# A change to a kernel

A Trainium2 kernel in Tile for eight cores. Each change is traced through the code before it is run; then its result is given, and at the end why.

## The inputs

From the reference program:

~~~python
D_MODEL = 1024
BATCH = 1
SEQ = 512
DEPTH = 2
CHUNK = 64
N_A_LAYERS = DEPTH // 2
N_B_LAYERS = DEPTH - N_A_LAYERS
EPS = 1e-6
MA_HEADS = 8
MA_QK = 64
MA_V = D_MODEL // MA_HEADS
MA_CONV = 4
MA_QK_COLS = 2 * MA_HEADS * MA_QK
MA_PROJ = MA_QK_COLS + 2 * D_MODEL + 2 * MA_HEADS
SB_HEADS = 16
SB_DIM = D_MODEL // SB_HEADS
SB_BLOCK = 128
PEER_HEADS = 8
PEER_NKEYS = 128
PEER_EXPERTS = PEER_NKEYS * PEER_NKEYS
PEER_QDIM = 256
PEER_TOPK = 16
PEER_BLOCK = 128
kernel_name = 'hybrid_mlstm_stickbreaking_peer'
_drawn_inputs = setup_float32
def setup_float32(seed: int = 0) -> dict:
    key = jax.random.key(0)
    ks = jax.random.split(key, 24)
    f32 = jnp.float32
    d = D_MODEL
    def nrm(k, shape, scale):
        return jax.random.normal(k, shape, f32) * scale
    def gain(k, shape):
        return 1.0 + 0.02 * jax.random.normal(k, shape, f32)
    if_base = jnp.concatenate([jnp.zeros((MA_HEADS,), f32), jnp.linspace(3.0, 6.0, MA_HEADS, dtype=f32)])
    return {
        'x': nrm(ks[0], (BATCH, SEQ, d), 1.0),
        'c': nrm(ks[1], (BATCH, d), 1.0),
        'ada_w': nrm(ks[2], (DEPTH, d, 6 * d), 0.5 * d ** -0.5),
        'ada_b': nrm(ks[3], (DEPTH, 6 * d), 0.01),
        'norm_mix_g': gain(ks[4], (DEPTH, d)),
        'norm_ffn_g': gain(ks[5], (DEPTH, d)),
        'ma_w_in': nrm(ks[6], (N_A_LAYERS, d, MA_PROJ), d ** -0.5),
        'ma_conv_w': nrm(ks[7], (N_A_LAYERS, MA_CONV, MA_QK_COLS), MA_CONV ** -0.5),
        'ma_b_if': if_base + nrm(ks[8], (N_A_LAYERS, 2 * MA_HEADS), 0.1),
        'ma_hnorm_g': gain(ks[9], (N_A_LAYERS, MA_HEADS, MA_V)),
        'ma_w_out': nrm(ks[10], (N_A_LAYERS, d, d), d ** -0.5),
        'kv_ada_w': nrm(ks[11], (d, 2 * d), 0.5 * d ** -0.5),
        'kv_ada_b': nrm(ks[12], (2 * d,), 0.01),
        'kv_norm_g': gain(ks[13], (d,)),
        'kv_w': nrm(ks[14], (d, 2 * d), d ** -0.5),
        'k_norm_g': gain(ks[15], (SB_DIM,)),
        'sb_w_q': nrm(ks[16], (N_B_LAYERS, d, d), d ** -0.5),
        'sb_q_norm_g': gain(ks[17], (N_B_LAYERS, SB_DIM)),
        'sb_w_out': nrm(ks[18], (N_B_LAYERS, d, d), d ** -0.5),
        'peer_w_q': nrm(ks[19], (DEPTH, d, PEER_HEADS * PEER_QDIM), d ** -0.5),
        'peer_sub_keys': nrm(ks[20], (DEPTH, 2, PEER_NKEYS, PEER_QDIM // 2), (PEER_QDIM // 2) ** -0.5),
        'peer_u': nrm(ks[21], (DEPTH, PEER_EXPERTS, d), d ** -0.5),
        'peer_v': nrm(ks[22], (DEPTH, PEER_EXPERTS, d), PEER_HEADS ** -0.5),
    }
def setup_float32(seed=0):
    import zlib
    import numpy as np
    out = dict(_drawn_inputs(seed))
    spreads = {}
    factors = {'ada_b': 3.67,
     'norm_mix_g': 7.136,
     'norm_ffn_g': 4.581,
     'ma_hnorm_g': 8.0,
     'kv_ada_b': 8.0,
     'kv_norm_g': 8.0,
     'k_norm_g': 8.0,
     'sb_q_norm_g': 8.0}
    for name, (base, spread) in spreads.items():
        noise = np.random.default_rng([zlib.crc32(name.encode()), seed]).standard_normal(out[name].shape)
        drawn = base * np.exp(spread * noise) if base else spread * noise
        out[name] = __import__('jax').numpy.asarray(drawn.astype(out[name].dtype))
    for name, factor in factors.items():
        out[name] = (out[name] * factor).astype(out[name].dtype)
    return out
def setup_inputs():
    return {k: jnp.asarray(v).astype(jnp.bfloat16) for k, v in setup_float32(0).items()}
~~~

## The kernel

This version passes the check below. Parts that the changes do not touch are left out, as marked.

~~~python
from concourse import mybir, bass
from concourse.kernels.custom_comms.mesh import (
    tile_mesh_allgather_device,
    tile_mesh_alltoall_device,
    tile_mesh_reducescatter_device,
)
DEBUG = False
RG = [list(range(8))]
BF = mybir.dt.bfloat16
F16 = mybir.dt.float16
F32 = mybir.dt.float32
I32 = mybir.dt.int32
# ... lines 13 to 16 left out
LNEXP = "natural_log_exp_and_others"
# ... lines 18 to 30 left out
def kernel(tc, ins, outs):
    nc = tc.nc
    pid = nc.partition_id()
    V, S, T, P = nc.vector, nc.scalar, nc.tensor, nc.gpsimd
# ... lines 35 to 40 left out
    DI = mybir.DependencyInfo
    NOSYNC = DI(mybir.DependencyClass.NoSync, mybir.DependencyReason.DATA)
    SYNC = DI(mybir.DependencyClass.Sync, mybir.DependencyReason.DATA)
    tabs = {"pre": None, "cur": []}
    def use_set(name):
        p = S.preload_act_table_set(name)
        for i in tabs["cur"]:
            tc.add_manual_dep(p.ins, i.ins.name, NOSYNC, reason="table set order")
        if tabs["pre"] is not None:
            tc.add_manual_dep(p.ins, tabs["pre"].ins.name, NOSYNC, reason="table set order")
        tabs["pre"], tabs["cur"] = p, []
    def tact(*a, **k):
        i = S.activation(*a, **k)
# ... lines 54 to 59 stand in the diff
        if len(chain) >= 4:
            tc.add_manual_dep(i.ins, chain[-4].ins.name, SYNC, reason="prefetch depth")
        chain.append(i)
        return i
    with ExitStack() as top:
        const = top.enter_context(tc.sbuf_pool(name="const", bufs=1))
        big = top.enter_context(tc.sbuf_pool(name="big", bufs=1))
        bv = top.enter_context(tc.sbuf_pool(name="bv", bufs=1))
# ... lines 68 to 70 left out
        def bank(name, tag, dt=F32, shape=(128, 512)):
            return (ps4 if tag == "mm" else ps).tile(list(shape), dt, name=name, tag=tag)
        stc = const.tile([8, 128], BF, name="stc")
        ld(out=stc[:], in_=ins["c"][0].rearrange("(k p) -> k p", p=128))
        st = const.tile([128, 128], BF, name="st")
        V.memset(st[:], 0.0)
        ld(out=st[0:12, :], in_=ins["ada_b"][:, :].rearrange("l (b p) -> (l b) p", p=128))
        aw = big.tile([128, 8, 2048], BF, name="aw", tag="wq")
        for k in range(0, 8, 4):
            ld(out=aw[:, k : k + 4, 0:768], in_=ins["ada_w"][0].rearrange("(k p) e -> p k e", p=128)[:, k : k + 4, :])
        use_set(LNEXP)
# ... lines 82 to 87 stand in the diff
        ldp(out=st[64:68, 64:128], in_=ins["ma_conv_w"][0][:, bass.ds(pid * 64 + 512, 64)])
        bif = const.tile([1, 16], BF, name="bif")
        ldp(out=bif[:], in_=ins["ma_b_if"][:, :])
        ldp(out=st[12:14, :], in_=ins["kv_ada_b"][:].rearrange("(b p) -> b p", p=128))
        ldp(out=st[32:48, :], in_=ins["norm_ffn_g"][:, :].rearrange("l (b p) -> (l b) p", p=128))
        ldp(out=st[48:56, :], in_=ins["kv_norm_g"][:].rearrange("(b p) -> b p", p=128))
# ... lines 94 to 103 stand in the diff
        V.tensor_copy(out=pair[64:128, 0:64], in_=idf[64:128, 64:128])
        onesf = const.tile([128, 128], F32, name="onesf")
        V.memset(onesf[:], 1.0)
        one_row = onesf[0:1, :]
        one16 = const.tile([1, 512], F16, name="one16")
        V.memset(one16[:], 1.0)
        headones = const.tile([128, 128], BF, name="headones")
# ... lines 111 to 133 left out
        cols = const.tile([128, 128], F32, name="cols")
        adaG = [const.tile([128, 8, 6], F32, name="adaG0"), const.tile([128, 48], F32, name="adaG1")]
        adaK = const.tile([128, 16], F32, name="adaK")
        cs2 = const.tile([128, 8, 2], F16, name="cs2")
        a1k = const.tile([128, 8], F32, name="a1k")
        adaG1 = const.tile([128, 8, 8], F32, name="adaGx")
        kTs = const.tile([128, 2, 2, 128], BF, name="kTs")
        wout = big.tile([128, 8, 1024], BF, name="wout", tag="wout")
        uT = big.tile([128, 8, 2048], BF, name="uT", tag="uT")
# ... lines 143 to 172 stand in the diff
            np_ = ssq.shape[0]
            tact(r[:], ssq, ACT.Ln, bias=epsc[0:np_, :], scale=1.0 / n)
            tact(r[:], r[:], ACT.Exp, scale=-0.5)
            return r
        def bcast_row(pool, vec, name, tag):
            vb = pool.tile([128, 4, 2, 64], F32, name="vb" + name, tag="vb")
            V.tensor_copy(out=vb[:], in_=vec.rearrange("p (n k) -> p k n", n=2).unsqueeze(3).to_broadcast([128, 4, 2, 64]))
            pr = bank("pr" + name, "u")
# ... lines 181 to 185 left out
        def own_norm_T(pool, name):
            junk = pool.tile([128, 512], F32, name="junk" + name, tag="X0")
            ssq = pool.tile([128, 1], F32, name="ssq" + name, tag="ssq")
            S.activation(junk[:], x_own[:], ACT.Square, accum_out=ssq[:])
            pss = bank("pss" + name, "u", F32, (128, 1))
            T.matmul(pss[:], lhsT=pair[:], rhs=ssq[:], start=True, stop=True)
            r = pool.tile([128, 1], F32, name="rs" + name)
            V.tensor_scalar(r[:], pss[:], 1.0 / 1024.0, EPS, ALU.mult, ALU.add)
            P.tensor_tensor(r[:], r[:], nhalf[:], ALU.pow)
            xn = pool.tile([128, 512], F32, name="xn" + name, tag="X1")
# ... lines 196 to 208 stand in the diff
        def v_load(L):
            t = bv.tile([128, 16, 1024], BF, name="vv", tag="vv")
            vs = ins["peer_v"][L].rearrange("(i j) d -> j i d", j=128)
            for i in range(16):
                bulk(out=t[:, i : i + 1, :], in_=vs[:, i : i + 1, :])
            return t
        with tc.sbuf_pool(name="m0", bufs=1) as m0:
            xnat = m0.tile([128, 4, 1024], BF, name="xnat")
# ... lines 217 to 222 left out
            wg16 = m0.tile([128, 8, 16], BF, name="wg16")
# ... lines 224 to 226 left out
            hng = m0.tile([128, 128], BF, name="hng")
            ld(out=hng[:], in_=ins["ma_hnorm_g"][0].to_broadcast([128, 128]))
            xob = m0.tile([128, 512], BF, name="xob")
            for n in range(2):
                ld(out=xob[64 * n : 64 * n + 64, :], in_=ins["x"][0][bass.ds(pid * 64, 64), n * 512 : (n + 1) * 512])
# ... lines 232 to 238 stand in the diff
            pcc = bank("pcc", "u", BF, (128, 8))
            T.transpose(pcc[:], stc[:], idb[0:8, 0:8])
# ... lines 241 to 252 stand in the diff
            V.tensor_copy(out=abc[:], in_=pcb[:])
            a0 = ada_cols(aw, 6, abc, "0")
            tile_mesh_allgather_device(tc, adaG[0][:], a0[:], "R p f -> S p R f", replica_groups=RG)
            A0 = adaG[0][:].rearrange("p r b -> p (r b)")
            pc = bank("pc", "t", BF, (128, 128))
            T.transpose(pc[:], st[:], idb[:])
            V.tensor_copy(out=cols[:], in_=pc[:])
            xT = m0.tile([128, 8, 512], BF, name="xT")
            ssq = m0.tile([128, 4], F32, name="ssq0")
# ... lines 262 to 275 stand in the diff
            tact(lnm[:], ssq[:], ACT.Ln, bias=epsc[:], scale=1.0 / 1024.0)
            tact(rs0[:], lnm[:], ACT.Exp, scale=-0.5)
# ... lines 278 to 293 stand in the diff
            V.tensor_copy(out=sh16[:], in_=A0[:, 0:8])
            wgf = m0.tile([128, 8, 2], F32, name="wgf")
# ... lines 296 to 301 left out
            V.tensor_mul(out=wgx[:], in0=wgf[:], in1=gs[:].unsqueeze(2).to_broadcast([128, 8, 2]))
            wg4 = m0.tile([128, 8, 4], F16, name="wg4")
            V.tensor_copy(out=wg4[:, :, 0:2], in_=wgx[:])
# ... lines 305 to 311 stand in the diff
            brow = m0.tile([1, 384], F16, name="brow")
            def shift_row(c0, c1, name):
                pb = bank(name, "u", F32, (1, c1 - c0))
                for k in range(8):
                    T.matmul(pb[:], lhsT=sh16[:, k : k + 1], rhs=w4[:, k, c0:c1], start=k == 0, stop=k == 7)
                S.copy(out=brow[:, c0:c1], in_=pb[:])
            shift_row(0, 128, "pbq")
            pgb = bank("pgb", "u", F32, (1, 2))
# ... lines 320 to 323 left out
            pg = bank("pg", "t", F32, (128, 4, 4))
            for a in range(4):
                for k in range(8):
                    T.matmul(pg[:, a, :], lhsT=xT[:, k, a * 128 : (a + 1) * 128], rhs=wg4[:, k, :], start=k == 0, stop=k == 7)
# ... lines 328 to 336 stand in the diff
            gt = m0.tile([128, 4, 2], F32, name="gt")
            V.tensor_add(out=gt[:], in0=g4[:, :, 0:2], in1=g4[:, :, 2:4])
            V.tensor_add(out=gt[:], in0=gt[:], in1=pgB[:].unsqueeze(1).to_broadcast([128, 4, 2]))
            ft = gt[:, :, 1]
            fe = m0.tile([128, 4], F32, name="fe")
            S.activation(fe[:], ft, ACT.Abs)
            tact(fe[:], fe[:], ACT.Exp, scale=-1.0)
            tact(fe[:], fe[:], ACT.Ln, bias=1.0)
# ... lines 345 to 382 left out
            ce = m0.tile([128, 512], F32, name="ce", tag="ce")
# ... lines 384 to 390 left out
            V.tensor_mul(out=kT[:], in0=cv[64:128, :], in1=ce[64:128, :])
# ... lines 392 to 396 left out
            for a2 in range(2):
                pv = bank("pv", "mm", F32, (128, 2, 256))
                for j in range(2):
# ... lines 400 to 406 stand in the diff
            tact(so[:], so[:], ACT.Ln, bias=1.0)
            tact(so[:], so[:], ACT.Exp, scale=-1.0)
            P.tensor_mul(out=so[:], in0=so[:], in1=hng[:].unsqueeze(1).to_broadcast([128, 4, 128]))
# ... lines 410 to 416 stand in the diff
                pS = bank("pS", "mm")
                T.matmul(pS[:, 0:w], lhsT=kT[:, a * 128 : (a + 1) * 128], rhs=qT[:, a * 128 : 512], start=True, stop=True)
                W = m0.tile([128, w], F16, name="W%d" % a)
                V.scalar_tensor_tensor(W[:], pS[:, 0:w], 1.0 / 128.0, D[:], ALU.mult, ALU.mult)
                Ws.append(W)
            yT = m0.tile([128, 8, 64], F16, name="yT")
            pns = [bank("pn", "mm", F32, (128, 2, 129)) for _ in range(2)]
# ... lines 424 to 426 left out
            for j in range(2):
# ... lines 428 to 435 left out
                for i in range(2):
                    jk2 = m0.tile([128, 128], F32, name="jk2", tag="jk2")
                    S.activation(jk2[:], pn[:, i, 0:128], ACT.Square, scale=rec[:, i : i + 1], accum_out=sq[:, i : i + 1])
                tact(sq[:], sq[:], ACT.Ln, bias=epsc[:], scale=1.0 / 128.0)
                tact(sq[:], sq[:], ACT.Exp, scale=-0.5)
                V.tensor_mul(out=rec[:], in0=rec[:], in1=sq[:])
                pyT = bank("pyT", "t", F16, (128, 256))
                for i in range(2):
# ... lines 444 to 454 stand in the diff
            dbg("x0a", x_own[:])
            for L in range(2):
                pk = bank("pk", "u", BF, (128, 2, 128))
# ... lines 458 to 478 stand in the diff
                kT = kTs[:, L]
                gs2 = p.tile([128, 8], F32, name="gs2")
# ... lines 481 to 490 stand in the diff
                with tc.manual_schedule(engines={mybir.EngineType.PE, mybir.EngineType.Activation}):
                    qT = p.tile([128, 16, 64], F16, name="qTp", tag="X2")
                    pSs = [bank("pSp", "t", F32, (128, 4, 128)) for _ in range(2)]
                    pqs = [bank("pqp", "mm", F32, (128, 8, 64)) for _ in range(2)]
                    for hh in range(2):
                        for b in range(8):
                            blk = hh * 8 + b
                            for k in range(8):
                                T.matmul(pqs[hh][:, b, :], lhsT=wq[:, k, blk * 128 : (blk + 1) * 128], rhs=h2[:, k, :], start=k == 0, stop=k == 7)
                    S.copy(out=qT[:, 0:8], in_=pqs[0][:])
                    V.tensor_copy(out=qT[:, 8:12], in_=pqs[1][:, 0:4])
                    S.copy(out=qT[:, 12:16], in_=pqs[1][:, 4:8])
                    for hh in range(2):
# ... lines 504 to 510 stand in the diff
                            pa = bank("pact", "mm", F32, (128, 512))
# ... lines 512 to 525 stand in the diff
                    for g in range(2):
                        V.scalar_tensor_tensor(sp[:, 4 * g : 4 * g + 4].bitcast(I32), pSs[g][:].bitcast(I32), -128, iota_i[:].unsqueeze(1).to_broadcast([128, 4, 128]), ALU.bitwise_and, ALU.bitwise_or)
# ... lines 528 to 533 left out
                    V.tensor_add(out=cand[:, :, 0:64].rearrange("p c (a b) -> p c a b", b=16), in0=v4[:, :, 0, 0:4].unsqueeze(3).to_broadcast([128, 4, 4, 16]), in1=v4[:, :, 1, :].unsqueeze(2).to_broadcast([128, 4, 4, 16]))
# ... lines 535 to 551 left out
                    V.tensor_copy(out=ah[:].rearrange("p s (k c) -> p s k c", c=4), in_=ai[:])
                    cat = p.tile([128, 3, 64], F16, name="cat")
# ... lines 554 to 560 stand in the diff
                        oh4 = oh[:].rearrange("p a (k c) -> p a k c", c=4)
                        V.tensor_mul(out=oh4, in0=oh4, in1=ih[:, s].unsqueeze(2).to_broadcast([128, 16, 16, 4]))
# ... lines 563 to 566 left out
                    V.tensor_scalar(e1[:], d[:], -1.0, 1.0, ALU.mult, ALU.add)
                    V.reciprocal(e1[:], e1[:])
                    V.scalar_tensor_tensor(d[:], d[:], 1.0, e1[:], ALU.add, ALU.mult)
# ... lines 570 to 578 left out
                    sc = p.tile([128, 3, 64], F16, name="scT")
                    V.tensor_copy(out=sc[:], in_=pc[:])
                    Gr, Gss, Gpair = [], {}, []
                    def gates(g):
                        pc_, q2 = g // 2, g % 2
                        if not q2:
                            Gss[pc_] = p.tile([128, 8, 16, 16], F16, name="Gs", tag="Gs%d" % (pc_ % 2))
                        Gs = Gss[pc_]
                        ts = slice(g * 8, g * 8 + 8)
                        Aq = p.tile([128, 128, 8], F16, name="Aq", tag="X%d" % (2 * q2))
                        Bq = p.tile([128, 128, 8], F16, name="Bq", tag="X%d" % (2 * q2 + 1))
                        V.tensor_tensor(Aq[:], iota8[:], sc[:, 0, ts].unsqueeze(1).to_broadcast([128, 128, 8]), ALU.is_equal)
                        (P if q2 else V).tensor_mul(out=Aq[:], in0=Aq[:], in1=sc[:, 2, ts].unsqueeze(1).to_broadcast([128, 128, 8]))
                        V.tensor_tensor(Bq[:], iota8[:], sc[:, 1, ts].unsqueeze(1).to_broadcast([128, 128, 8]), ALU.is_equal)
                        for q in range(2):
                            pG = bank("pG", "t", F32, (128, 4, 128))
                            for tt in range(4):
                                T.matmul(pG[:, tt, :], lhsT=Bq[:, :, q * 4 + tt], rhs=Aq[:, :, q * 4 + tt], start=True, stop=True)
                            o = (q2 * 2 + q) * 4
                            S.copy(out=Gs[:].rearrange("p d i t -> p t (d i)")[:, o : o + 4, :], in_=pG[:])
                        if q2:
                            if pc_ % 2 == 0:
                                Gpair.append(p.tile([128, 2, 8, 16, 16], F16, name="Gr%d" % pc_, tag="Gr%d" % pc_))
# ... lines 602 to 615 stand in the diff
                    W = act[:, :, k]
                    for i0 in range(0, 16, 4):
                        V.tensor_mul(out=W[:, i0 : i0 + 4], in0=W[:, i0 : i0 + 4], in1=Gr[k].rearrange("p r i t -> p i r t")[:, i0 : i0 + 4])
                D = p.tile([128, 512], F16, name="D")
                for k in range(4):
                    W = act[:, :, k]
# ... lines 622 to 636 stand in the diff
            nxt["wout"] = big.tile([128, 8, 1024], BF, name="wout_1", tag="wout")
# ... lines 638 to 644 stand in the diff
        def tail0(p, k, D):
# ... lines 646 to 652 stand in the diff
            gk = m1.tile([128, 8], F32, name="gk")
            V.scalar_tensor_tensor(gk[:], adaK[:, 8:16], 1.0, cols[:, 48:56], ALU.add, ALU.mult)
            shq = m1.tile([128, 8], F16, name="shq")
            V.tensor_copy(out=shq[:], in_=A[1][:, 0:8])
            shk = m1.tile([128, 8], F16, name="shk")
            V.tensor_copy(out=shk[:], in_=adaK[:, 0:8])
            pT = own_norm_T(m1, "m1")
            xh = m1.tile([128, 8, 64], F16, name="xh")
            V.tensor_copy(out=xh[:].rearrange("p (n k) t -> p n k t", n=2), in_=pT)
            xG = m1.tile([128, 8, 8, 64], F16, name="xG")
            tile_mesh_allgather_device(tc, xG[:].rearrange("p r k t -> p r (k t)"), xh[:].rearrange("p k t -> p (k t)"), "R p f -> S p R f", replica_groups=RG)
            ws1 = m1.tile([128, 8, 384], F16, name="ws1")
            for k in range(8):
                V.tensor_scalar(ws1[:, k, 0:128], wq1[:, k, :], gq[:, k : k + 1], None, ALU.mult)
                S.activation(ws1[:, k, 128:384], wkv[:, k, :], ACT.Copy, scale=gk[:, k : k + 1])
            pb1 = bank("pb1", "u", F32, (1, 384))
# ... lines 669 to 672 left out
            brow1 = m1.tile([1, 384], F16, name="brow1")
            S.copy(out=brow1[:], in_=pb1[:])
# ... lines 675 to 692 stand in the diff
                pp = proj_T(j, "pqk")
                sq = m1.tile([128, 512], BF, name="sq%d" % j)
                S.activation(sq[:], pp[:], ACT.Square)
                pss = bank("pss1", "t")
                T.matmul(pss[:], lhsT=headones[:], rhs=sq[:], start=True, stop=True)
                rs = m1.tile([128, 512], F32, name="rsq%d" % j)
                tact(rs[:], pss[:], ACT.Ln, bias=epsc[:], scale=1.0 / 64.0)
                tact(rs[:], rs[:], ACT.Exp, scale=-0.5)
# ... lines 701 to 704 left out
            pv = proj_T(2, "pv1")
            vT = m1.tile([128, 512], F16, name="vT")
            V.tensor_copy(out=vT[:], in_=pv[:])
            pvt = bank("pvt", "u", F16, (128, 4, 128))
            for a in range(4):
                T.transpose(pvt[:, a, :], vT[:, a * 128 : (a + 1) * 128], idh[:])
            vn = m1.tile([128, 4, 128], F16, name="vn")
            V.tensor_copy(out=vn[:], in_=pvt[:])
# ... lines 713 to 724 stand in the diff
                    Lm = m1.tile([128, w], F16, name="Lm%d_%d" % (a, h))
                    V.tensor_mul(out=Lm[:, 0:128], in0=sp[:, 0:128], in1=strict01[:])
                    if a < 3:
                        V.tensor_copy(out=Lm[:, 128:w], in_=sp[:, 128:w])
                    sps[a, h], Ls[a, h] = sp, Lm
# ... lines 730 to 736 stand in the diff
                    for b in range(a, 4):
                        T.matmul(pb[:, (b - a) * 128 : w], lhsT=negtri[:] if b == a else negones[:], rhs=Ls[b, h][:], start=False, stop=b == 3)
                    sp = sps[a, h]
                    V.tensor_sub(out=sp[:], in0=pb[:, 0:w], in1=sp[:])
# ... lines 741 to 766 stand in the diff
~~~

## The check

Each version is built for the chip and then run in the instruction-level simulator with its race detector on. The run must end, and the outputs must be finite and agree with the reference within bounds. A version can fail by a data race, a semaphore race, a deadlock, NaN or inf, wrong values, a read of memory that it has not written, or a refusal by the build. The simulator fills memory that was never written with NaN and refuses most reads of bytes that still belong to an earlier tile. Tile gives a tile its slot at its first write; tiles of one tag take their slots in the order in which the code first writes them, while other ready work may be reordered; a deadlock over slots is found when the kernel is built.

## Change 1, to the kernel above

~~~diff
--- before.py
+++ after.py
@@ -54,6 +54,10 @@
         tc.add_manual_dep(i.ins, tabs["pre"].ins.name, NOSYNC, reason="table set order")
         tabs["cur"].append(i)
         return i
+    def behind(i, j):
+        tc.add_manual_dep(i.ins, j.ins.name, NOSYNC, reason="issue order")
+        return i
+    last, nxt = {}, {}
     chain = []
     def bulk(out, in_):
         i = ld(out=out, in_=in_)
@@ -82,6 +86,10 @@
         idf = const.tile([128, 128], F32, name="idf")
         P.memset(idf[:], 0.0)
         P.affine_select(out=idf[:], in_=idf[:], compare_op=ALU.not_equal, fill=1.0, base=0, pattern=[[-1, 128]], channel_multiplier=1)
+        idb = const.tile([128, 128], BF, name="idb")
+        V.tensor_copy(out=idb[:], in_=idf[:])
+        idh = const.tile([128, 128], F16, name="idh")
+        V.tensor_copy(out=idh[:], in_=idf[:])
         ldp = nc.gpsimd.dma_start
         ldp(out=st[16:32, :], in_=ins["norm_mix_g"][:, :].rearrange("l (b p) -> (l b) p", p=128))
         ldp(out=st[64:68, 0:64], in_=ins["ma_conv_w"][0][:, bass.ds(pid * 64, 64)])
@@ -94,10 +102,11 @@
         for h in range(2):
             ldp(out=st[80:81, 64 * h : 64 * h + 64], in_=ins["sb_q_norm_g"][:, :])
             ldp(out=st[81:82, 64 * h : 64 * h + 64], in_=ins["k_norm_g"][:].unsqueeze(0))
-        idb = const.tile([128, 128], BF, name="idb")
-        V.tensor_copy(out=idb[:], in_=idf[:])
-        idh = const.tile([128, 128], F16, name="idh")
-        V.tensor_copy(out=idh[:], in_=idf[:])
+        warm = const.tile([128, 512], BF, name="warm")
+        V.memset(warm[:], 0.5)
+        for _ in range(14):
+            pw = bank("pw", "u")
+            T.matmul(pw[:], lhsT=warm[:, 0:128], rhs=warm[:], start=True, stop=True)
         pair = const.tile([128, 128], F32, name="pair")
         V.tensor_copy(out=pair[:], in_=idf[:])
         V.tensor_copy(out=pair[0:64, 64:128], in_=idf[0:64, 0:64])
@@ -143,30 +152,32 @@
         wkv = big.tile([128, 8, 256], BF, name="wkv")
         wq1 = big.tile([128, 8, 128], BF, name="wq1")
         x_own = res.tile([128, 512], F32, name="x_own")
-        def u_load(L, pool, tag):
-            t = pool.tile([128, 16, 1024], BF, name="un%d" % L, tag=tag)
-            for e in range(0, 16):
+        def u_load(L, t, es):
+            for e in es:
                 bulk(out=t[:, e, :], in_=ins["peer_u"][L][e * 128 : (e + 1) * 128, :])
-            return t
         def u_transpose(un, uT, es, after=None, eng=lambda e: V if e % 2 else S):
             for e in es:
                 pt = bank("ptu", "u", BF, (128, 8, 128))
                 for k in range(8):
                     t = T.transpose(pt[:, k, :], un[:, e, k * 128 : (k + 1) * 128], idb[:])
                     if after is not None:
-                        tc.add_manual_dep(t.ins, after.ins.name, NOSYNC, reason="issue order")
+                        behind(t, after)
+                last["ut"] = t
                 if eng(e) is V:
                     V.tensor_copy(out=uT[:, :, e * 128 : (e + 1) * 128], in_=pt[:])
                 else:
                     S.copy(out=uT[:, :, e * 128 : (e + 1) * 128], in_=pt[:])
-        def ada_cols(wt, nb, bias, name):
+        def ada_cols(wt, nb, bias, name, after=None):
             pa = bank("pa" + name, "u", F32, (128, nb, 2))
             for b in range(nb):
                 for k in range(8):
-                    T.matmul(pa[:, b, :], lhsT=wt[:, k, b * 128 : (b + 1) * 128], rhs=cs2[:, k, :], start=k == 0, stop=k == 7)
+                    m = T.matmul(pa[:, b, :], lhsT=wt[:, k, b * 128 : (b + 1) * 128], rhs=cs2[:, k, :], start=k == 0, stop=k == 7)
+                    if after is not None:
+                        behind(m, after)
             o = const.tile([128, nb], F32, name="ada_o" + name)
             V.tensor_add(out=o[:], in0=pa[:, :, 0], in1=bias[:, 0:nb])
-            V.tensor_add(out=o[:], in0=o[:], in1=pa[:, :, 1])
+            last["ada"] = V.tensor_add(out=o[:], in0=o[:], in1=pa[:, :, 1])
+            last["pa"] = m
             return o
         def rstd_of(pool, ssq, n, name):
             r = pool.tile(list(ssq.shape), F32, name=name)
@@ -196,13 +207,13 @@
             V.tensor_scalar(xn[:], x_own[:], r[:], None, ALU.mult)
             pt = bank("pT" + name, "mm", F32, (128, 4, 2, 64))
             for k in range(4):
-                T.transpose(pt[:, k].rearrange("p n t -> p (n t)"), xn[:, k * 128 : (k + 1) * 128], idf[:])
+                last["pT"] = T.transpose(pt[:, k].rearrange("p n t -> p (n t)"), xn[:, k * 128 : (k + 1) * 128], idf[:])
             return pt[:].rearrange("p k n t -> p n k t")
         def out_proj_residual(pool, yA, w, g, name):
             py = bank("py" + name, "mm")
             for k in range(8):
                 for n in range(2):
-                    T.matmul(py[64 * n : 64 * n + 64, :], lhsT=yA[:, k, :], rhs=w[:, k, n * 512 : (n + 1) * 512], start=k == 0, stop=k == 7)
+                    last["py"] = T.matmul(py[64 * n : 64 * n + 64, :], lhsT=yA[:, k, :], rhs=w[:, k, n * 512 : (n + 1) * 512], start=k == 0, stop=k == 7)
             tmp = pool.tile([128, 512], F32, name="tmp" + name, tag="X3")
             V.tensor_mul(out=tmp[:], in0=py[:], in1=g[:])
             V.tensor_add(out=x_own[:], in0=x_own[:], in1=tmp[:])
@@ -232,7 +243,8 @@
             kn = m0.tile([128, 2, 2, 128], BF, name="kn")
             for L in range(2):
                 ld(out=kn[:, L], in_=ins["peer_sub_keys"][L].rearrange("s n k -> n s k"))
-            un0 = u_load(0, bv, "vv")
+            un0 = bv.tile([128, 16, 1024], BF, name="un0", tag="vv")
+            u_load(0, un0, range(8))
             wo0 = ins["ma_w_out"][0].rearrange("(k p) e -> p k e", p=128)
             for k in range(8):
                 bulk(out=wout[:, k : k + 1, :], in_=wo0[:, k : k + 1, :])
@@ -241,12 +253,12 @@
             ccol = m0.tile([128, 8], F32, name="ccol")
             V.tensor_copy(out=ccol[:], in_=pcc[:])
             sc = m0.tile([128, 8], F32, name="sc")
-            tact(sc[:], ccol[:], ACT.Exp, scale=-1.0)
+            i_sc = tact(sc[:], ccol[:], ACT.Exp, scale=-1.0)
             V.tensor_scalar(sc[:], sc[:], 1.0, None, ALU.add)
             V.reciprocal(sc[:], sc[:])
             V.tensor_mul(out=sc[:], in0=sc[:], in1=ccol[:])
             V.tensor_copy(out=cs2[:, :, 0], in_=sc[:])
-            V.tensor_sub(out=cs2[:, :, 1], in0=sc[:], in1=cs2[:, :, 0])
+            i_cs = V.tensor_sub(out=cs2[:, :, 1], in0=sc[:], in1=cs2[:, :, 0])
             pcb = bank("pcb", "u", BF, (128, 12))
             T.transpose(pcb[:], st[0:12, :], idb[0:12, 0:12])
             abc = m0.tile([128, 12], F32, name="abc")
@@ -262,14 +274,14 @@
             for a in range(4):
                 pt = bank("px", "mm", BF, (128, 8, 128))
                 for k in range(8):
-                    T.transpose(pt[:, k, :], xnat[:, a, k * 128 : (k + 1) * 128], idb[:])
-                jk = m0.tile([128, 1024], F32, name="jk", tag="jk")
+                    behind(T.transpose(pt[:, k, :], xnat[:, a, k * 128 : (k + 1) * 128], idb[:]), last["pa"])
+                jk = m0.tile([128, 1024], F32, name="jk", tag="jk%d" % (a % 2))
                 if a % 2:
-                    S.copy(out=xT[:, :, a * 128 : (a + 1) * 128], in_=pt[:])
-                    V.scalar_tensor_tensor(jk[:], xnat[:, a, :], 1.0, xnat[:, a, :], ALU.mult, ALU.mult, accum_out=ssq[:, a : a + 1])
+                    behind(S.copy(out=xT[:, :, a * 128 : (a + 1) * 128], in_=pt[:]), i_sc)
+                    behind(V.scalar_tensor_tensor(jk[:], xnat[:, a, :], 1.0, xnat[:, a, :], ALU.mult, ALU.mult, accum_out=ssq[:, a : a + 1]), last["ada"])
                 else:
-                    V.tensor_copy(out=xT[:, :, a * 128 : (a + 1) * 128], in_=pt[:])
-                    S.activation(jk[:], xnat[:, a, :], ACT.Square, accum_out=ssq[:, a : a + 1])
+                    behind(V.tensor_copy(out=xT[:, :, a * 128 : (a + 1) * 128], in_=pt[:]), last["ada"])
+                    behind(S.activation(jk[:], xnat[:, a, :], ACT.Square, accum_out=ssq[:, a : a + 1]), i_sc)
             rs0 = m0.tile([128, 4], F32, name="rs0")
             inv0 = m0.tile([128, 4], F32, name="inv0")
             lnm = m0.tile([128, 4], F32, name="lnm")
@@ -278,16 +290,6 @@
             tact(inv0[:], lnm[:], ACT.Exp, scale=0.5)
             nrs = m0.tile([128, 4], F32, name="nrs")
             V.tensor_scalar(nrs[:], rs0[:], -1.0, None, ALU.mult)
-            prow = bank("prow", "u", F32, (1, 512))
-            pR = bank("pR", "u")
-            for a in range(4):
-                T.matmul(prow[:, a * 128 : (a + 1) * 128], lhsT=inv0[:, a : a + 1], rhs=idf[:], start=True, stop=True)
-            for a in range(4):
-                T.matmul(pR[:, a * 128 : (a + 1) * 128], lhsT=rs0[:, a : a + 1].to_broadcast([128, 128]), rhs=idf[:], start=True, stop=True)
-            invrow = m0.tile([1, 512], F16, name="invrow")
-            S.copy(out=invrow[:], in_=prow[:])
-            Rb = m0.tile([128, 512], F32, name="Rb")
-            S.copy(out=Rb[:], in_=pR[:])
             gs = m0.tile([128, 8], F32, name="gs")
             V.scalar_tensor_tensor(gs[:], A0[:, 8:16], 1.0, cols[:, 16:24], ALU.add, ALU.mult)
             sh16 = m0.tile([128, 8], F16, name="sh16")
@@ -305,7 +307,7 @@
             V.tensor_sub(out=wg4[:, :, 2:4], in0=wgx[:], in1=wg4[:, :, 0:2])
             w4s = m0.tile([128, 8, 384], F16, name="w4s")
             for k in range(8):
-                if k % 3 == 2:
+                if k in (1, 4, 7):
                     S.activation(w4s[:, k, :], w4[:, k, :], ACT.Copy, scale=gs[:, k : k + 1])
                 else:
                     V.tensor_scalar(w4s[:, k, :], w4[:, k, :], gs[:, k : k + 1], None, ALU.mult)
@@ -328,9 +330,19 @@
             pgB = bank("pgB", "u", F32, (128, 2))
             T.matmul(pgB[:], lhsT=one_row, rhs=gbr[:], start=True, stop=True)
             pq = bank("pq", "mm")
-            T.matmul(pq[:], lhsT=brow[:, 0:128], rhs=invrow[:], start=True, stop=False)
-            for k in range(8):
-                last_pq = T.matmul(pq[:], lhsT=w4s[:, k, 0:128], rhs=xT[:, k, :], start=False, stop=k == 7)
+            for k in range(8):
+                T.matmul(pq[:], lhsT=w4s[:, k, 0:128], rhs=xT[:, k, :], start=k == 0, stop=False)
+            prow = bank("prow", "u", F32, (1, 512))
+            pR = bank("pR", "u")
+            for a in range(4):
+                T.matmul(prow[:, a * 128 : (a + 1) * 128], lhsT=inv0[:, a : a + 1], rhs=idf[:], start=True, stop=True)
+            for a in range(4):
+                T.matmul(pR[:, a * 128 : (a + 1) * 128], lhsT=rs0[:, a : a + 1].to_broadcast([128, 128]), rhs=idf[:], start=True, stop=True)
+            invrow = m0.tile([1, 512], F16, name="invrow")
+            S.copy(out=invrow[:], in_=prow[:])
+            Rb = m0.tile([128, 512], F32, name="Rb")
+            S.copy(out=Rb[:], in_=pR[:])
+            T.matmul(pq[:], lhsT=brow[:, 0:128], rhs=invrow[:], start=False, stop=True)
             shift_row(128, 384, "pbv")
             g4 = m0.tile([128, 4, 4], F32, name="g4")
             V.tensor_mul(out=g4[:], in0=pg[:], in1=rs0[:].unsqueeze(2).to_broadcast([128, 4, 4]))
@@ -400,7 +412,7 @@
                     a = 2 * a2 + j
                     T.matmul(pv[:, j, :], lhsT=invrow[:, a * 128 : (a + 1) * 128], rhs=brow[:, 128:384], start=True, stop=False)
                     for k in range(8):
-                        T.matmul(pv[:, j, :], lhsT=xT[:, k, a * 128 : (a + 1) * 128], rhs=w4s[:, k, 128:384], start=False, stop=k == 7)
+                        last["pv"] = T.matmul(pv[:, j, :], lhsT=xT[:, k, a * 128 : (a + 1) * 128], rhs=w4s[:, k, 128:384], start=False, stop=k == 7)
                     V.tensor_scalar(v1[:, a, 0:128], pv[:, j, 0:128], rs0[:, a : a + 1], None, ALU.mult)
                     V.tensor_scalar(so[:, a, :], pv[:, j, 128:256], nrs[:, a : a + 1], 44.0, ALU.mult, ALU.min)
             tact(so[:], so[:], ACT.Exp)
@@ -410,7 +422,7 @@
             Ws = []
             for a in range(4):
                 w = 512 - a * 128
-                D = m0.tile([128, w], F32, name="D%d" % a, tag=["jk", "ce", "D2", "D3"][a])
+                D = m0.tile([128, w], F32, name="D%d" % a, tag=["jk0", "jk1", "D2", "D3"][a])
                 tact(D[:, 0:128], dg[:, a, :], ACT.Exp, bias=gcol[:, a : a + 1], scale=-1.0)
                 if a < 3:
                     tact(D[:, 128:w], Mb[:, (a + 1) * 128 :], ACT.Exp, bias=gcol[:, a : a + 1], scale=-1.0)
@@ -444,11 +456,13 @@
                     b = 2 * j + i
                     yb = m0.tile([128, 128], F16, name="yb%d" % b)
                     V.scalar_tensor_tensor(yb[:], pn[:, i, 0:128], rec[:, i : i + 1], so[:, b, :], ALU.mult, ALU.mult)
-                    T.transpose(pyT[:, i * 128 : (i + 1) * 128], yb[:], idh[:])
+                    last["pyT"] = T.transpose(pyT[:, i * 128 : (i + 1) * 128], yb[:], idh[:])
                 V.tensor_copy(out=yT[:, 4 * j : 4 * j + 4].rearrange("p r t -> p (r t)"), in_=pyT[:])
             dbg("yT", yT[:])
             yA = m0.tile([128, 8, 64], F16, name="yA")
             tile_mesh_alltoall_device(tc, yA[:], yT[:], replica_groups=RG)
+            u_transpose(un0, uT, range(4), after=last["pv"], eng=lambda e: S)
+            u_transpose(un0, uT, range(4, 8), after=last["pyT"])
             V.tensor_copy(out=x_own[:], in_=xob[:])
             g1 = bcast_row(m0, A0[:, 16:24], "g10", "X2")
             out_proj_residual(m0, yA, wout, g1, "0")
@@ -458,21 +472,18 @@
                 for s in range(2):
                     T.transpose(pk[:, s, :], kn[:, L, s, :], idb[:])
                 V.tensor_copy(out=kTs[:, L], in_=pk[:])
-            u_transpose(un0, uT, range(16), after=last_pq, eng=lambda e: V if e % 3 == 2 else S)
             wq = big.tile([128, 8, 2048], BF, name="wq", tag="wq")
             for k in range(8):
                 for n in range(2):
                     bulk(out=wq[:, k, n * 1024 : (n + 1) * 1024], in_=ins["peer_w_q"][0][k * 128 : (k + 1) * 128, n * 1024 : (n + 1) * 1024])
+            u_load(0, un0, range(8, 16))
+            u_transpose(un0, uT, range(8, 16), after=last["py"], eng=lambda e: S)
             aw1 = bv.tile([128, 8, 1024], BF, name="aw1", tag="vv")
             for k in range(8):
                 bulk(out=aw1[:, k, 0:768], in_=ins["ada_w"][1][k * 128 : (k + 1) * 128, :])
             for k in range(0, 8, 4):
                 bulk(out=aw1[:, k : k + 4, 768:1024], in_=ins["kv_ada_w"][:, :].rearrange("(k p) e -> p k e", p=128)[:, k : k + 4, :])
-            a1 = ada_cols(aw1[:, :, 0:768], 6, cols[:, 6:12], "1")
-            ak = ada_cols(aw1[:, :, 768:1024], 2, cols[:, 12:14], "k")
-            V.tensor_copy(out=a1k[:, 0:6], in_=a1[:])
-            V.tensor_copy(out=a1k[:, 6:8], in_=ak[:])
-            v0 = v_load(0)
+            nxt["aw1"] = aw1
         A = [adaG[0][:].rearrange("p r b -> p (r b)"), adaG[1][:]]
         def peer(L, wq, uT, vv, after_q, tail, next_set):
             with tc.sbuf_pool(name="p%d" % L, bufs=1) as p:
@@ -481,10 +492,12 @@
                 V.scalar_tensor_tensor(gs2[:], A[L][:, 32:40], 1.0, cols[:, 32 + 8 * L : 40 + 8 * L], ALU.add, ALU.mult)
                 pT = own_norm_T(p, "f%d" % L)
                 use_set(GELU)
-                h2f = p.tile([128, 8, 64], F32, name="h2f", tag="X3")
-                V.tensor_mul(out=h2f[:].rearrange("p (n k) t -> p n k t", n=2), in0=pT, in1=gs2[:].rearrange("p (n k) -> p n k", n=2).unsqueeze(3).to_broadcast([128, 2, 4, 64]))
                 h2 = p.tile([128, 8, 64], F16, name="h2")
-                V.tensor_add(out=h2[:], in0=h2f[:], in1=A[L][:, 24:32].unsqueeze(2).to_broadcast([128, 8, 64]))
+                for k in range(8):
+                    if k % 3 == 2:
+                        S.activation(h2[:, k, :], pT[:, k // 4, k % 4, :], ACT.Identity, scale=gs2[:, k : k + 1], bias=A[L][:, 24 + k : 25 + k])
+                    else:
+                        V.tensor_scalar(h2[:, k, :], pT[:, k // 4, k % 4, :], gs2[:, k : k + 1], A[L][:, 24 + k : 25 + k], ALU.mult, ALU.add)
                 hG = p.tile([128, 8, 8, 64], F16, name="hG", tag="hG")
                 tile_mesh_allgather_device(tc, hG[:].rearrange("p r k t -> p r (k t)"), h2[:].rearrange("p k t -> p (k t)"), "R p f -> S p R f", replica_groups=RG)
                 dbg("h2_%d" % L, h2[:])
@@ -504,7 +517,6 @@
                         for c in range(4):
                             for s in range(2):
                                 T.matmul(pSs[c // 2][64 * hh : 64 * hh + 64, (c % 2) * 2 + s, :], lhsT=qT[:, hh * 8 + c * 2 + s, :], rhs=kT[:, s, :], start=True, stop=True)
-                    after_q()
                     act = p.tile([128, 16, 4, 8, 16], F16, name="act")
                     def phase1(i0, i1):
                         for i in range(i0, i1):
@@ -512,14 +524,7 @@
                             for k in range(8):
                                 T.matmul(pa[:].rearrange("p (r t) -> p r t", t=64), lhsT=uT[:, k, i * 128 : (i + 1) * 128], rhs=hG[:, :, k, :], start=k == 0, stop=k == 7)
                             tact(act[:, i].rearrange("p k r t -> p r k t"), pa[:].rearrange("p (r k t) -> p r k t", r=8, k=4), ACT.Gelu)
-                    phase1(0, 2)
-                    g2 = p.tile([128, 1024], F32, name="g2")
-                    for n in range(2):
-                        pr = bank("prg2", "u")
-                        for k in range(4):
-                            T.matmul(pr[:, k * 128 : (k + 1) * 128], lhsT=A[L][:, 40 + n * 4 + k : 41 + n * 4 + k].to_broadcast([128, 128]), rhs=idf[:], start=True, stop=True)
-                        S.copy(out=g2[:, n * 512 : (n + 1) * 512], in_=pr[:])
-                    phase1(2, 5)
+                    phase1(0, 4)
                     sp = p.tile([128, 8, 128], F32, name="sp", tag="X0")
                     sp2 = p.tile([128, 8, 128], F32, name="sp2", tag="X1")
                     vt = p.tile([128, 8, 16], F32, name="vt")
@@ -554,7 +559,7 @@
                     d = p.tile([128, 4, 16], F32, name="d")
                     V.tensor_sub(out=d[:], in0=w[:], in1=w[:, :, 0:1].to_broadcast([128, 4, 16]))
                     tact(d[:], d[:], ACT.Tanh, scale=0.5)
-                    phase1(5, 8)
+                    phase1(4, 7)
                     for s in range(2):
                         oh = p.tile([128, 16, 64], F16, name="oh", tag="X%d" % s)
                         V.tensor_tensor(oh[:].rearrange("p a (x y) -> p a x y", y=8), ah[:, s].rearrange("p (x y) -> p x y", y=8).unsqueeze(1).to_broadcast([128, 16, 8, 8]), iota8[:, 0:16, :].unsqueeze(2).to_broadcast([128, 16, 8, 8]), ALU.is_equal)
@@ -602,14 +607,18 @@
                             G = Gpair[-1][:, pc_ % 2]
                             tile_mesh_alltoall_device(tc, G.rearrange("p r i t -> p r (i t)"), Gs[:].rearrange("p r i t -> p r (i t)"), replica_groups=RG)
                             Gr.append(G)
-                    gates(0)
-                    for i in range(8, 16):
-                        phase1(i, i + 1)
-                        if i < 11:
-                            gates(2 * (i - 8) + 1)
-                            gates(2 * (i - 8) + 2)
-                        elif i == 11:
-                            gates(7)
+                    phase1(7, 8)
+                    for g in range(8):
+                        gates(g)
+                        if g == 0:
+                            after_q()
+                        phase1(8 + g, 9 + g)
+                    g2 = p.tile([128, 1024], F32, name="g2")
+                    for n in range(2):
+                        pr = bank("prg2", "u")
+                        for k in range(4):
+                            T.matmul(pr[:, k * 128 : (k + 1) * 128], lhsT=A[L][:, 40 + n * 4 + k : 41 + n * 4 + k].to_broadcast([128, 128]), rhs=idf[:], start=True, stop=True)
+                        S.copy(out=g2[:, n * 512 : (n + 1) * 512], in_=pr[:])
                 use_set(next_set)
                 dbg("act%d" % L, act[:])
                 for k in range(4):
@@ -622,15 +631,20 @@
                     for n in range(2):
                         po = bank("po", "mm")
                         for i in range(16):
-                            T.matmul(po[:], lhsT=W[:, i].rearrange("p r t -> p (r t)"), rhs=vv[:, i, n * 512 : (n + 1) * 512], start=i == 0, stop=i == 15)
+                            last["po"] = T.matmul(po[:], lhsT=W[:, i].rearrange("p r t -> p (r t)"), rhs=vv()[:, i, n * 512 : (n + 1) * 512], start=i == 0, stop=i == 15)
                         pt = p.tile([128, 512], F16, name="pt", tag="pt%d" % n)
                         V.tensor_mul(out=pt[:], in0=po[:], in1=g2[:, n * 512 : (n + 1) * 512])
                         tile_mesh_reducescatter_device(tc, D[64 * n + 16 * k : 64 * n + 16 * k + 16, :], pt[:], "R (S a) n -> S a n", replica_groups=RG, op=ALU.add)
                     tail(p, k, D)
                 dbg("D%d" % L, D[:])
-        nxt = {}
         kvw = ins["kv_w"][:, :].rearrange("(k p) e -> p k e", p=128)
         def after_q0():
+            aw1 = nxt["aw1"]
+            a1 = ada_cols(aw1[:, :, 0:768], 6, cols[:, 6:12], "1")
+            ak = ada_cols(aw1[:, :, 768:1024], 2, cols[:, 12:14], "k")
+            V.tensor_copy(out=a1k[:, 0:6], in_=a1[:])
+            V.tensor_copy(out=a1k[:, 6:8], in_=ak[:])
+            nxt["v"] = v_load(0)
             bulk(out=wkv[:, :, 0:128], in_=kvw[:, :, bass.ds(pid * 128, 128)])
             bulk(out=wkv[:, :, 128:256], in_=kvw[:, :, bass.ds(pid * 128 + 1024, 128)])
             bulk(out=wq1[:], in_=ins["sb_w_q"][0].rearrange("(k p) e -> p k e", p=128))
@@ -638,7 +652,8 @@
             wo1 = ins["sb_w_out"][0].rearrange("(k p) e -> p k e", p=128)
             for k in range(0, 8, 2):
                 bulk(out=nxt["wout"][:, k : k + 2, :], in_=wo1[:, k : k + 2, :])
-            nxt["un"] = u_load(1, big, "wq")
+            nxt["un"] = big.tile([128, 16, 1024], BF, name="un1", tag="wq")
+            u_load(1, nxt["un"], range(16))
         tile_mesh_allgather_device(tc, adaG1[:], a1k[:], "R p f -> S p R f", replica_groups=RG)
         V.tensor_copy(out=adaG[1][:].rearrange("p (r b) -> p r b", b=6), in_=adaG1[:, :, 0:6])
         V.tensor_copy(out=adaK[:].rearrange("p (r b) -> p r b", b=2), in_=adaG1[:, :, 6:8])
@@ -646,7 +661,9 @@
             if k == 3:
                 V.tensor_add(out=x_own[:], in0=x_own[:], in1=D[:])
                 dbg("x0p", x_own[:])
-        peer(0, wq, uT, v0, after_q0, tail0, LNEXP)
+        peer(0, wq, uT, lambda: nxt["v"], after_q0, tail0, LNEXP)
+        uT1 = big.tile([128, 8, 2048], BF, name="uT_1", tag="uT")
+        u_transpose(nxt["un"], uT1, range(6), after=last["po"])
         with tc.sbuf_pool(name="m1", bufs=1) as m1:
             gq = m1.tile([128, 8], F32, name="gq")
             V.scalar_tensor_tensor(gq[:], A[1][:, 8:16], 1.0, cols[:, 24:32], ALU.add, ALU.mult)
@@ -675,18 +692,13 @@
             qg = m1.tile([128, 1], F32, name="qg")
             V.tensor_scalar(qg[:], cols[:, 80:81], 0.125, None, ALU.mult)
             g1 = bcast_row(m1, A[1][:, 16:24], "g11", "X2")
-            uT1 = big.tile([128, 8, 2048], BF, name="uT_1", tag="uT")
-            u_transpose(nxt["un"], uT1, range(16))
-            wq1_ = big.tile([128, 8, 2048], BF, name="wq_1", tag="wq")
-            for k in range(8):
-                for n in range(2):
-                    bulk(out=wq1_[:, k, n * 1024 : (n + 1) * 1024], in_=ins["peer_w_q"][1][k * 128 : (k + 1) * 128, n * 1024 : (n + 1) * 1024])
-            v1_ = v_load(1)
+            u_transpose(nxt["un"], uT1, range(6, 13), after=last["pT"])
+            last["ut13"] = last["ut"]
             def proj_T(j, name):
                 pp = bank(name, "mm")
                 T.matmul(pp[:], lhsT=brow1[:, j * 128 : (j + 1) * 128], rhs=one16[:], start=True, stop=False)
                 for k in range(8):
-                    T.matmul(pp[:].rearrange("p (r t) -> p r t", t=64), lhsT=ws1[:, k, j * 128 : (j + 1) * 128], rhs=xG[:, :, k, :], start=False, stop=k == 7)
+                    behind(T.matmul(pp[:].rearrange("p (r t) -> p r t", t=64), lhsT=ws1[:, k, j * 128 : (j + 1) * 128], rhs=xG[:, :, k, :], start=False, stop=k == 7), last["ut13"])
                 return pp
             qkT = []
             for j in range(2):
@@ -713,12 +725,12 @@
             dbg("qkT0", qkT[0][:])
             dbg("qkT1", qkT[1][:])
             po = bank("po1", "u")
-            sps, Ls = {}, {}
+            sps, Ls, aTs = {}, {}, {}
             for h in range(2):
                 hp = slice(64 * h, 64 * h + 64)
                 for a in range(3, -1, -1):
                     w = 512 - 128 * a
-                    pz = bank("pz", "t")
+                    pz = bank("pz", "t" if h else "mm")
                     T.matmul(pz[:, 0:w], lhsT=qkT[1][hp, a * 128 : (a + 1) * 128], rhs=qkT[0][hp, a * 128 :], start=True, stop=True)
                     sp = m1.tile([128, w], F32, name="sp%d_%d" % (a, h))
                     tact(sp[:], pz[:, 0:w], ACT.Softplus)
@@ -730,7 +742,7 @@
             use_set(LNEXP)
             for h in range(2):
                 hp = slice(64 * h, 64 * h + 64)
-                for a in range(3, -1, -1):
+                for a in (range(4) if h else range(3, -1, -1)):
                     w = 512 - 128 * a
                     pb = bank("pb", "mm")
                     T.matmul(pb[:, 0:w], lhsT=qkT[1][hp, a * 128 : (a + 1) * 128], rhs=qkT[0][hp, a * 128 :], start=True, stop=False)
@@ -741,26 +753,33 @@
                     aT = m1.tile([128, w], F16, name="aT%d_%d" % (a, h))
                     tact(aT[:], sp[:], ACT.Exp)
                     V.tensor_mul(out=aT[:, 0:128], in0=aT[:, 0:128], in1=strict01[:])
-                    Ls[a, h] = (Ls[a, h], aT)[0]
-                    sps[a, h] = aT
+                    aTs[a, h] = aT
                 for a in range(4):
-                    T.matmul(po[hp, a * 128 :], lhsT=vn[:, a, 64 * h : 64 * h + 64], rhs=sps[a, h][:], start=a == 0, stop=a == 3)
+                    last["po1"] = T.matmul(po[hp, a * 128 :], lhsT=vn[:, a, 64 * h : 64 * h + 64], rhs=aTs[a, h][:], start=a == 0, stop=a == 3)
             oT = m1.tile([128, 8, 64], F16, name="oT")
-            V.tensor_copy(out=oT[:].rearrange("p r t -> p (r t)"), in_=po[:])
+            V.tensor_copy(out=oT[:, 0:4].rearrange("p r t -> p (r t)"), in_=po[:, 0:256])
+            S.copy(out=oT[:, 4:8].rearrange("p r t -> p (r t)"), in_=po[:, 256:512])
             dbg("oT", oT[:])
             oA = m1.tile([128, 8, 64], F16, name="oA")
             tile_mesh_alltoall_device(tc, oA[:], oT[:], replica_groups=RG)
+            u_transpose(nxt["un"], uT1, range(13, 16), after=last["po1"], eng=lambda e: V)
+            wq1_ = big.tile([128, 8, 2048], BF, name="wq_1", tag="wq")
+            for k in range(8):
+                for n in range(2):
+                    bulk(out=wq1_[:, k, n * 1024 : (n + 1) * 1024], in_=ins["peer_w_q"][1][k * 128 : (k + 1) * 128, n * 1024 : (n + 1) * 1024])
+            v1_ = v_load(1)
             out_proj_residual(m1, oA, nxt["wout"], g1, "1")
             dbg("x1a", x_own[:])
         def tail1(f, k, D):
             if k % 2 == 0:
                 return
             hb = k // 2
+            xo = f.tile([64, 512], BF, name="xo%d" % hb, tag="X%d" % hb)
             for n in range(2):
-                xo = f.tile([32, 512], BF, name="xo%d%d" % (hb, n), tag="X%d" % (2 * hb + n))
                 r = slice(64 * n + 32 * hb, 64 * n + 32 * hb + 32)
-                V.tensor_add(out=xo[:], in0=x_own[r, :], in1=D[r, :])
-                xa = f.tile([32, 8, 512], BF, name="xall%d%d" % (hb, n), tag=["hG", "Gr0", "hG", "Gr2"][2 * hb + n])
-                tile_mesh_allgather_device(tc, xa[:], xo[:], "R p f -> S p R f", replica_groups=RG)
-                nc.sync.dma_start(out=outs[0][0].rearrange("(r h t) (n f) -> h n t r f", h=2, t=32, n=2)[hb, n], in_=xa[:])
-        peer(1, wq1_, uT1, v1_, lambda: None, tail1, LNEXP)
+                V.tensor_add(out=xo[32 * n : 32 * n + 32, :], in0=x_own[r, :], in1=D[r, :])
+            xa = f.tile([64, 8, 512], BF, name="xall%d" % hb, tag=["hG", "Gr0"][hb])
+            tile_mesh_allgather_device(tc, xa[:], xo[:], "R p f -> S p R f", replica_groups=RG)
+            for n in range(2):
+                (nc.scalar if n else nc.sync).dma_start(out=outs[0][0].rearrange("(r h t) (n f) -> h n t r f", h=2, t=32, n=2)[hb, n], in_=xa[32 * n : 32 * n + 32])
+        peer(1, wq1_, uT1, lambda: v1_, lambda: None, tail1, LNEXP)
~~~

### Trace

1. The hunks in diff order.
 - 54: `behind` (NoSync edge), and the dicts `last` and `nxt`.
 - 82/94: `idb` and `idh` made earlier; `warm` plus 14 matmuls into `u` banks.
 - 143: `u_load` takes a tile and a range; `u_transpose` and `ada_cols` take `after` and fill `last`.
 - 196: `last["pT"]`, `last["py"]`.
 - 232, 241, 262: `un0` half loaded; edges on the x transposes; tags `jk0`, `jk1`.
 - 278, 305, 328: `prow`/`pR` moved; the `pq` group reordered.
 - 400, 410, 444: `last["pv"]`; D tags; `uT` transposes 0-7.
 - 458: `un0` second half; the `ada_cols` of `aw1`, the `a1k` copies and `v_load(0)` leave m0.
 - 481, 504, 554, 602: `h2` per k; `phase1`, `gates`, `after_q`, `g2` reordered.
 - 622, 638: `vv()` called lazily; `after_q0` gains the `ada_cols`, the `a1k` writes and `v_load`; `un1` by range.
 - 646, 675: `uT1` split.
 - 713, 730, 741: `pz` tag, `aTs`, split `oT` copy, `wq_1` later, 64-partition `xo`/`xa`.

2. Warm matmuls. `V.memset(warm[:], 0.5)` writes all 512 columns before `lhsT=warm[:, 0:128], rhs=warm[:]` reads them. The output is 512 fp32, one 2 KiB bank, with `start=True`. Nothing reads `pw`. A later tile in a `u` slot is a fresh tile with its own `start=True`, which by the Trainium skill clears the has_written bits of the bank. Nothing stale is carried. `idb` is needed by `T.transpose(pcc[:], stc[:], idb[0:8, 0:8])` and is now written earlier; its source `idf` is finished by the `affine_select` just before.

3. Names in `last`. `last["pa"] = m` and `last["ada"]` are set by `ada_cols(aw, 6, abc, "0")`, which is before the x loop. `i_sc` is set before that. `last["pv"]` is set in the a2 loop and `last["pyT"]` in the j loop, both before the two `u_transpose` calls that use them. `last["py"]` comes from `out_proj_residual(m0, ...)`, before `range(8, 16)`. Each edge goes from a later instruction to an earlier one on the same engine, so the edges form no cycle.

4. `un0` halves. `u_load(0, un0, range(8))` writes e = 0..7. Transposes use e = 0..3, 4..7, then 8..15 after `u_load(0, un0, range(8, 16))`. Every e is loaded before it is read. The late load writes e = 8..15, bytes no earlier transpose reads. `wq` (tag `wq`) needs `aw` released, whose readers are in `ada_cols(... "0")`. Closed.

5. The `pq` group. k = 0 has `start=True`, k = 1..7 add, then `T.matmul(pq[:], lhsT=brow[:, 0:128], rhs=invrow[:], start=False, stop=True)`. `brow[:, 0:128]` was written by `shift_row(0, 128, "pbq")`, and `invrow` just above. The group has one `first_mm` over a full bank, so the sum is unchanged. `pR` and `prow` are in separate tiles. `jk0`/`jk1` hold 1024 fp32, 4096 bytes; D0 needs 2048 and D1 1536, so both fit.

6. `h2`. `pT` is viewed `p n k t`, so `pT[:, k // 4, k % 4, :]` for k = 5 is n = 1, k = 1, which is feature block 5, matching `gs2[:, 5:6]` and `A[L][:, 29:30]`. VectorE has one PSUM tensor input plus pointer scalars, and ScalarE takes scale and bias pointers; both are legal by the Trainium skill.

7. The moved `a1k`. Removed from m0: `V.tensor_copy(out=a1k[:, 0:6], in_=a1[:])` and `V.tensor_copy(out=a1k[:, 6:8], in_=ak[:])`. Added in the body of `def after_q0():` at 12 spaces. Who reads `a1k`? `tile_mesh_allgather_device(tc, adaG1[:], a1k[:], ...)`. Its indentation is 8 spaces, the same as `def after_q0` and `def tail0`, so it is not in the function: it is traced when the body of the kernel reaches it, ahead of `peer(0, wq, uT, lambda: nxt["v"], after_q0, tail0, LNEXP)`.

8. When does `after_q0` run? Only in `peer`, by `if g == 0: after_q()` after `gates(0)`. So the traced order is: allgather reads `a1k`; `adaG[1]` and `adaK` are copied from its result; then `peer(0)` is entered; then `phase1(0,4)`, `(4,7)`, `(7,8)`, `gates(0)`, and only then the first write of `a1k`. Could Tile order the read after the write? Tile derives dependencies from traced accesses: a read traced first gives the later write a write-after-read edge. That puts the write behind the read, the wrong way round.

9. Could an earlier write exist? `a1k = const.tile([128, 8], F32, name="a1k")` has no memset beside it, and the hunk after it writes only other tiles. The printed lines hold no other writer. Before the change the m0 block wrote all 8 columns ahead of the allgather. Now, at the read, the tile has had no first write, hence no slot content of its own. The consequence reaches far: `A[1]` feeds `gq`, `gs2` and `g2` of layer 1, and `adaK` feeds `gk`. This is a read of memory never written.

10. Other places in layer 0. `nxt["aw1"]` is set before `peer`; `nxt["v"]` is filled at g = 0 while `vv()` is first called in the po loop, later, so the lambda is sound. `v_load(0)` takes tag `vv` after the matmuls on `aw1`, which precede it. `un1` takes the `wq` slot after `pqs` has read `wq`. `phase1` covers 0-3, 4-6, 7, then 8+g for g = 0..7: all 16 once. `g2` is written before its first use in `V.tensor_mul(out=pt[:], ...)`.

11. Layer 1. `uT_1` takes tag `uT` after the `phase1` readers; e = 0..5, 6..12, 13..15 covers 16. `wq_1` is now written after the last transpose of `un1`, which shares its slot. For h = 1 the ascending a loop reads `Ls[b, h]`, all made in the earlier loop, and `aTs` no longer overwrites `sps`. The two `oT` copies read one bank of one tile from two engines; Tile serializes such same-bank pairs.

12. The output. `xo` is [64, 512], both n halves written at partitions 0 and 32. `xa` is 8·512·2 = 8192 bytes, `Gr0` is 2·8·16·16·2 = 8192 and `hG` is 8192. Each DMA takes 32 partitions of [8, 512], matching `t r f`. Closed.

13. Weighing. Steps 2 to 6 and 10 to 12 leave nothing open. Step 8 is certain on every schedule, since the traced order itself puts the `a1k` read before its only printed writes. It comes before any layer 1 arithmetic, so NaN in an output would only be its consequence; a refusal while building for a tile without a slot is the lesser alternative. The forecast is a failure by reading unwritten memory.

Verdict before the run: it reads memory that it has not written, or goes out of bounds (chance of passing: 4 in 100).

### Result

The version read memory that it had not written, or went out of bounds.

~~~text
concourse.bass_interp.WorkerFailure: Worker process crashed during simulation: 3 (exit code 1), 5 (exit code 1)
Worker 3 raised RuntimeError: Attempt to read data for sbuf tensor a1k_216 (id: 32) accessed memory that's uninitialized
(The other workers' errors are in this exception's `raised`, and on stderr.)
~~~

## Trying a fix

Steps 7 to 9 of the trace found this fault: `a1k_216` in the message is the const tile `a1k`, read by the allgather into `adaG1` before `after_q0` has written it. A repair has to gather after both `a1k` copies; right behind them in `after_q0` keeps the moved work together.

~~~diff
--- before.py
+++ after.py
@@ -645,4 +645,7 @@
             V.tensor_copy(out=a1k[:, 0:6], in_=a1[:])
             V.tensor_copy(out=a1k[:, 6:8], in_=ak[:])
+            tile_mesh_allgather_device(tc, adaG1[:], a1k[:], "R p f -> S p R f", replica_groups=RG)
+            V.tensor_copy(out=adaG[1][:].rearrange("p (r b) -> p r b", b=6), in_=adaG1[:, :, 0:6])
+            V.tensor_copy(out=adaK[:].rearrange("p (r b) -> p r b", b=2), in_=adaG1[:, :, 6:8])
             nxt["v"] = v_load(0)
             bulk(out=wkv[:, :, 0:128], in_=kvw[:, :, bass.ds(pid * 128, 128)])
@@ -655,7 +658,4 @@
             nxt["un"] = big.tile([128, 16, 1024], BF, name="un1", tag="wq")
             u_load(1, nxt["un"], range(16))
-        tile_mesh_allgather_device(tc, adaG1[:], a1k[:], "R p f -> S p R f", replica_groups=RG)
-        V.tensor_copy(out=adaG[1][:].rearrange("p (r b) -> p r b", b=6), in_=adaG1[:, :, 0:6])
-        V.tensor_copy(out=adaK[:].rearrange("p (r b) -> p r b", b=2), in_=adaG1[:, :, 6:8])
         def tail0(p, k, D):
             if k == 3:
~~~

The gather is now traced behind the two copies that fill columns 0 to 7 of `a1k`, and the copies into `adaG[1]` and `adaK` still precede their first readers in `m1` and in the second `peer`. No tile is added, so no space total grows. The gather now sits inside the manually scheduled block, where the collectives of `gates` already sit. What remains is a second fault that the early stop hid, in the reordered layers; a pass is the likelier outcome. Chance of passing: 82 in 100.

The patched version passed the check.

The run confirms that the reordered kernel passes the whole check in the simulator; the patched version was not run on a chip. The patch cures the fault, since the gather now reads columns that this run has computed. It takes back no part of change 1. It gives up only the early place of the gather, now behind `gates(0)`. No run tested a hunk alone.

## Why change 1 failed

Tile takes dependencies from the traced order, so a read traced before its tile's only writers has no producer, and the later writes are at most held behind it. The rule comes from Tile's tracking of accesses. Before the change, the m0 block protected the gather by writing all of `a1k` ahead of it. A chip would be harmed too (not run): the gather would take whatever bytes `a1k` holds, and layer 1 takes its scales, shifts and gates from them.

The trace in hindsight. Steps 8 and 9 decided it, and they hold: the first gives the traced order, the second finds no other printed writer.

The first result settles the alternative left open in step 13, a refusal while building: the version built and stopped in simulation on the read itself. The patched version keeps the rest of change 1, so what steps 2 to 6 and 10 to 12 closed passed together in the simulator.

To carry over. When writes move into a callback that is called later, find every reader that needs what they write and check that it is traced after the call; Tile orders accesses as they are traced and will not turn an early read into a later one.
